# A change to a kernel

A Trainium2 kernel in Tile. Each change is traced through the code before it is run; then its result is given, and at the end why.

## The inputs

From the reference program:

~~~python
D_MODEL = 1024
BATCH = 1
SEQ = 512
DEPTH = 1
DEC_BATCH = 8
DEC_SEQ = 1
PAST_LEN = 2048
PAGE_SIZE = 128
RET_DK = 256
RET_HEADS = D_MODEL // RET_DK
RET_DV = 2 * RET_DK
RET_QK = RET_HEADS * RET_DK
RET_V = RET_HEADS * RET_DV
RET_CHUNK = 128
ROPE_BASE = 10000.0
ATT_GROUPS = ((128, 1), (512, 4), (2048, 16))
N_GROUPS = len(ATT_GROUPS)
ATT_HPG = 4
ATT_HD = 128
ATT_HEADS = N_GROUPS * ATT_HPG
ATT_W = ATT_HEADS * ATT_HD
ATT_OUT = ATT_HPG * ATT_HD
ATT_STREAM_WIN = 128
FFN_HIDDEN = -(-8 * D_MODEL // (3 * 256)) * 256
EPS = 1e-6
IN_WIDTHS = (RET_QK, RET_QK, RET_V, RET_V, ATT_W, ATT_W, ATT_W, D_MODEL, D_MODEL)
IN_TOTAL = sum(IN_WIDTHS)
IN_SPLIT_IDX = tuple(int(c) for c in np.cumsum(IN_WIDTHS)[:-1])
kernel_name = "retnet_longnet_gated_hybrid"
_drawn_inputs = setup_inputs
def setup_inputs(seed: int = 0) -> dict:
    key = jax.random.key(seed)
    ks = jax.random.split(key, 16)
    nrm = jax.random.normal
    f32 = jnp.float32
    return {
        "x_prompt": nrm(ks[0], (BATCH, SEQ, D_MODEL), f32),
        "x_sample": nrm(ks[1], (DEC_BATCH, DEC_SEQ, D_MODEL), f32),
        "state_ret": 0.1 * nrm(ks[2], (DEPTH, DEC_BATCH, RET_HEADS, RET_DK, RET_DV), f32),
        "cache_kv_w128": nrm(ks[3], (DEPTH, DEC_BATCH, min(ATT_GROUPS[0][0], PAST_LEN), 2, ATT_HPG, ATT_HD), f32),
        "cache_kv_w512": nrm(ks[4], (DEPTH, DEC_BATCH, min(ATT_GROUPS[1][0], PAST_LEN), 2, ATT_HPG, ATT_HD), f32),
        "cache_kv_w2048": nrm(ks[5], (DEPTH, DEC_BATCH, min(ATT_GROUPS[2][0], PAST_LEN), 2, ATT_HPG, ATT_HD), f32),
        "ln1_g": 1.0 + 0.02 * nrm(ks[6], (DEPTH, D_MODEL), f32),
        "w_in": nrm(ks[7], (DEPTH, D_MODEL, IN_TOTAL), f32) * D_MODEL ** -0.5,
        "ret_gn_g": 1.0 + 0.02 * nrm(ks[8], (DEPTH, RET_V), f32),
        "w_pa": nrm(ks[9], (DEPTH, RET_V, D_MODEL), f32) * RET_V ** -0.5,
        "w_pb": nrm(ks[10], (DEPTH, ATT_OUT, D_MODEL), f32) * ATT_OUT ** -0.5,
        "w_o": nrm(ks[11], (DEPTH, D_MODEL, D_MODEL), f32) * D_MODEL ** -0.5,
        "ln2_g": 1.0 + 0.02 * nrm(ks[12], (DEPTH, D_MODEL), f32),
        "w_ffn_in": nrm(ks[13], (DEPTH, D_MODEL, 2 * FFN_HIDDEN), f32) * D_MODEL ** -0.5,
        "w_ffn_out": nrm(ks[14], (DEPTH, FFN_HIDDEN, D_MODEL), f32) * FFN_HIDDEN ** -0.5,
        "lnf_g": 1.0 + 0.02 * nrm(ks[15], (D_MODEL,), f32),
    }
def setup_inputs(seed=0):
    import zlib
    import numpy as np
    out = dict(_drawn_inputs(seed))
    spreads = {}
    factors = {'ret_gn_g': 8.0,
     'ln2_g': 4.059,
     'lnf_g': 8.016,
     'cache_kv_w128': 4.132,
     'cache_kv_w512': 4.227,
     'cache_kv_w2048': 4.32}
    for name, (base, spread) in spreads.items():
        noise = np.random.default_rng([zlib.crc32(name.encode()), seed]).standard_normal(out[name].shape)
        drawn = base * np.exp(spread * noise) if base else spread * noise
        out[name] = __import__('jax').numpy.asarray(drawn.astype(out[name].dtype))
    for name, factor in factors.items():
        out[name] = (out[name] * factor).astype(out[name].dtype)
    return out
~~~

## The kernel

This version passes the check below. Parts that the changes do not touch are left out, as marked.

~~~python
from collections import deque
from contextlib import ExitStack
import concourse.bass as bass
import concourse.tile as tile
from concourse import mybir
from concourse._compat import with_exitstack
F32 = mybir.dt.float32
F32R = mybir.dt.float32r
AF = mybir.ActivationFunctionType
ALU = mybir.AluOpType
AX = mybir.AxisListType
PSUM = bass.MemoryType.PSUM
DRAM = bass.MemoryType.DRAM
EPS = 1e-6
T, NS, C, D = 512, 8, 520, 1024
HF, HT = 260, 256
RH, DK, DV = 4, 256, 512
AH, HD = 4, 128
DILS = (1, 4, 16)
NFF = 22
NSUB = 194
GAMMA = [1.0 - 2.0 ** (-5.0 - h) for h in range(RH)]
@with_exitstack
def tile_hybrid_layer(
    ctx: ExitStack,
    tc: tile.TileContext,
    xT, wall, state, ck0, ck1, ck2, vecs, trig, dmat, consts, lnf,
    y_p, y_s, s_p, s_s, kvp0, kvs0, kvp1, kvs1, kvp2, kvs2,
):
    nc = tc.nc
    caches = (ck0, ck1, ck2)
    kvps = (kvp0, kvp1, kvp2)
    kvss = (kvs0, kvs1, kvs2)
    V, A, G_, PE, SP = nc.vector, nc.scalar, nc.gpsimd, nc.tensor, nc.sync
    cpool = ctx.enter_context(tc.tile_pool(name="cpool", bufs=1))
    wpool = ctx.enter_context(tc.tile_pool(name="wpool", bufs=3))
    bpool = ctx.enter_context(tc.tile_pool(name="bpool", bufs=1))
    dpool = ctx.enter_context(tc.tile_pool(name="dpool", bufs=1, space=DRAM))
    pmain = ctx.enter_context(tc.tile_pool(name="pmain", bufs=2, space=PSUM))
    pside = ctx.enter_context(tc.tile_pool(name="pside", bufs=3, space=PSUM))
    ctx.enter_context(tc.manual_schedule())
    def open_pool(name, side):
        return tc.alloc_tile_pool(name=name, bufs=1, side=side, reuse_waits="tile")
    def halves(ap):
        return ap.rearrange("p (f c) -> p f c", f=2)
    def tokv(ap):
        return halves(ap)[:, :, :HT]
    def smpv(ap):
        return halves(ap)[:, :, HT:HF]
    def tcol(t):
        return t + (4 if t >= HT else 0)
    def f32(ap):
        return ap.bitcast(F32)
    rp = open_pool("rp", "right")
    vec = cpool.tile([128, 40], F32, name="vec")
    warm = cpool.tile([128, 1], F32, name="warm")
    G_.memset(warm, 0.0)
    A.dma_start(vec, vecs)
    A.activation(warm, warm, AF.Square)
    xa = rp.tile([128, 4, C], F32, tag="g", name="xa")
    xb = [rp.tile([128, 2, C], F32, tag="st", bufs=4, name=f"xb{i}") for i in range(2)]
    xraw = [xa[:, k, :] for k in range(4)] + [xb[k // 2][:, k % 2, :] for k in range(4)]
    cst = cpool.tile([128, 788], F32, name="cst")
    ident = cst[:, 0:128]
    bones = cst[:, 128:256]
    mask0 = cst[:, 256:512]
    masks = (None, cst[:, 512:640], cst[:, 640:768])
    kdec = cst[:, 768:784].rearrange("p (h j) -> p h j", h=4)
    ones1 = cst[:, 784:785]
    mhalf = cst[:, 785:786]
    g1v, g2v, gfv, gnv = vec[:, 0:8], vec[:, 8:16], vec[:, 16:24], vec[:, 24:40]
    tracks = {"P": deque(), "S": deque()}
    pattern = ["P"]
    tick = [0]
    delayed = []
    def later(n, fn):
        delayed.append([n, fn])
    def run_delayed(all_=False):
        for e in list(delayed):
            e[0] -= 1
            if all_ or e[0] <= 0:
                delayed.remove(e)
                e[1]()
    def step(name):
        q = tracks[name]
        while q:
            try:
                next(q[0])
                return
            except StopIteration:
                q.popleft()
    def pump():
        run_delayed()
        for name in pattern[tick[0] % len(pattern)]:
            step(name)
        tick[0] += 1
    def drain(name=None, all_=True):
        for nm in (name,) if name else ("P", "S"):
            while tracks[nm]:
                run_delayed()
                step(nm)
        if not name:
            run_delayed(True)
    def push(name, gen):
        tracks[name].append(gen)
        return gen
    def finish(name, gen):
        while gen in tracks[name]:
            run_delayed()
            step(name)
    raw, split = {}, {}
    NRAW = 5
    def load_sub(s):
        if s < NSUB:
            raw[s] = wpool.tile([128, 1024], F32, tag="raw", bufs=NRAW, name=f"raw{s}")
            SP.dma_start(raw[s], wall[s])
    def split_sub(s):
        if s >= NSUB or s in split:
            return
        r = raw.pop(s)
        h = wpool.tile([128, 1024], F32R, tag="wh", name=f"wh{s}")
        l = wpool.tile([128, 1024], F32R, tag="wl", name=f"wl{s}")
        A.activation(h, r, AF.Copy)
        split[s] = (h, l)
        def low():
            V.tensor_tensor(l, r, f32(h), op=ALU.subtract)
            load_sub(s + NRAW)
        later(2, low)
    SP.dma_start(xa[:, 0:2, :], xT[:, 0:2, :])
    load_sub(0)
    SP.dma_start(xa[:, 2:4, :], xT[:, 2:4, :])
    SP.dma_start(xb[0], xT[:, 4:6, :])
    SP.dma_start(xb[1], xT[:, 6:8, :])
    A.dma_start(cst, consts)
    tr = rp.tile([128, 2, C], F32, name="tr")
    A.dma_start(tr, trig)
    for i in range(1, NRAW):
        load_sub(i)
    pos = [0]
    def product(pm, n, k, nk, src, fs):
        h, l = split[n // 8]
        j = n % 8
        wh, wl = h[:, j * 128:(j + 1) * 128], l[:, j * 128:(j + 1) * 128]
        xh, xl = src(k)
        for w, x, first, last in ((wh, xh, k == 0, False), (wh, xl, False, False), (wl, xh, False, k == nk - 1)):
            for f in fs:
                PE.matmul(pm[:, f, :HF], w, x[:, f * HF:(f + 1) * HF], start=first, stop=last)
    def unit(nk, src, evac=None):
        pm = pmain.tile([128, 2, 512], F32, tag="pm", name="pm")
# ... lines 150 to 157 left out
        if evac:
            evac(pm[:, :, :HF])
        return pm[:, :, :HF]
    def sbank(name="sp"):
        return pside.tile([128, 512], F32, tag="s", name=name)
    def abank(name="acc"):
        return pside.tile([128, 512], F32, tag="acc", bufs=1, name=name)
    def pe_T(out, in_, n=128):
        PE.transpose(out, in_, ident[:n, :n])
    BL = 65
    def rstd_rows(pool, ssq, rows, ncol, n, tag):
        v = pool.tile([128, 8], F32, tag=tag + "v", bufs=2, name="v")
        V.tensor_scalar(v[:rows, :ncol], ssq, 1.0 / n, EPS, op0=ALU.mult, op1=ALU.add)
        r = pool.tile([128, 8], F32, tag=tag + "r", bufs=2, name="r")
        G_.tensor_tensor(r[:rows, :ncol], v[:rows, :ncol], mhalf[:rows].to_broadcast([rows, ncol]), op=ALU.pow)
        return r
    def bcast_cols(out, r, rows, ncol):
        for j in range(ncol):
            PE.matmul(out[:, j, :], r[:rows, j:j + 1].to_broadcast([rows, 128]), ident[:rows, :rows],
                      start=True, stop=True)
    X0 = bpool.tile([128, 16, C], F32R, tag="bg", name="X0")
    X = bpool.tile([128, 16, C], F32R, tag="bx", name="X")
    def tmp(name="t"):
        return rp.tile([128, C], F32, tag="t", bufs=6, name=name)
    sqs = {}
    ssum = []
    def x0_split(k):
        A.activation(X0[:, k, :], xraw[k], AF.Copy, scale=g1v[:, k:k + 1])
        V.scalar_tensor_tensor(X0[:, 8 + k, :], xraw[k], g1v[:, k:k + 1], f32(X0[:, k, :]), op0=ALU.mult,
                               op1=ALU.subtract)
    def x0_square(k):
        sqs[k] = tmp("sq")
        A.activation(sqs[k], xraw[k], AF.Square)
        if k % 2:
            V.tensor_tensor(sqs[k], sqs[k], sqs[k - 1], op=ALU.add)
            ssum.append(sqs[k])
    x0_split(0)
    h0 = wpool.tile([128, 1024], F32R, tag="wh", name="wh0")
    l0 = wpool.tile([128, 1024], F32R, tag="wl", name="wl0")
    for i in range(2):
        q = slice(512 * i, 512 * i + 512)
        A.activation(h0[:, q], raw[0][:, q], AF.Copy)
        V.tensor_tensor(l0[:, q], raw[0][:, q], f32(h0[:, q]), op=ALU.subtract)
        x0_split(1 + i)
    split[0] = (h0, l0)
    raw.pop(0)
    load_sub(NRAW)
    for k in range(3, 8):
        x0_split(k)
# ... lines 207 to 209 left out
    rs1 = rp.tile([128, C], F32, tag="rs", name="rs1")
    trs = rp.tile([128, 2, C], F32, tag="kth", name="trs")
    def gen_norm1():
        for i in range(4):
            yield
        for i, j in ((0, 1), (2, 3), (0, 2)):
            G_.tensor_tensor(ssum[i], ssum[i], ssum[j], op=ALU.add)
        for i in range(6):
            yield
        sp = sbank()
        for j in range(8):
            PE.matmul(sp[:BL, j:j + 1], ssum[0][:, BL * j:BL * j + BL], ones1, start=True, stop=True)
        yield
        r = rstd_rows(rp, sp[:BL, :8], BL, 8, D, "n1")
        for _ in range(3):
            yield
        sps = (sbank(), sbank())
        for f in range(2):
            bcast_cols(sps[f][:, :HF].rearrange("p (j c) -> p j c", c=BL), r[:, 4 * f:4 * f + 4], BL, 4)
        yield
        for f in range(2):
            V.tensor_copy(rs1[:, f * HF:(f + 1) * HF], sps[f][:, :HF])
        for i in range(2):
            V.tensor_tensor(trs[:, i, :], tr[:, i, :], rs1, op=ALU.mult)
    def gen_xnorm():
        for k in range(8):
            xn = tmp("xn")
            V.scalar_tensor_tensor(xn, xraw[k], g1v[:, k:k + 1], rs1, op0=ALU.mult, op1=ALU.mult)
            A.activation(X[:, k, :], xn, AF.Copy)
            V.tensor_tensor(X[:, 8 + k, :], xn, f32(X[:, k, :]), op=ALU.subtract)
            yield
            yield
    def x0src(k):
        return X0[:, k, :], X0[:, 8 + k, :]
    def xsrc(k):
        return X[:, k, :], X[:, 8 + k, :]
    qm = rp.tile([128, 2, 256], F32, name="qm")
    G_.memset(qm, 0.0)
    SCO = (0, 512, 896, 1152)
    scs = [rp.tile([128, 1408], F32R, name=f"sc{i}") for i in range(2)]
    for i in range(2):
        G_.memset(f32(scs[i][:, 1152:1280]), 0.0)
    vd = [dpool.tile([8, DV], F32, name=f"vd{h}") for h in range(RH)]
    for h in range(RH):
        Dt = rp.tile([128, T], F32, tag="Dt", bufs=1, name="Dt")
        A.dma_start(Dt, dmat[:, h, :])
        tens = {}
        def rot(which):
            st = {}
            t = trs if h == 0 else tr
            cosv, sinv = halves(t[:, 0, :]), halves(t[:, 1, :])
            def ev0(pm):
                a, b = tmp("ra"), tmp("rb")
                V.tensor_tensor(halves(a), pm, cosv, op=ALU.mult)
                V.tensor_tensor(halves(b), pm, sinv, op=ALU.mult)
                st["a"], st["b"] = a, b
            def ev1(pm):
                a, b = st["a"], st["b"]
                full = rp.tile([128, 2, T], F32, tag=which + "T", name=which + "T")
                smp = rp.tile([128, 2, NS], F32, tag=which + "s", bufs=2, name=which + "s")
# ... lines 270 to 272 left out
                V.tensor_tensor(halves(d), pm, cosv, op=ALU.mult)
                for i, (u, w, op) in enumerate(((a, c, ALU.subtract), (b, d, ALU.add))):
                    V.tensor_tensor(halves(full[:, i, :]), tokv(u), tokv(w), op=op)
                    V.tensor_tensor(halves(smp[:, i, :]), smpv(u), smpv(w), op=op)
# ... lines 277 to 280 left out
        def gen_scores(h, tens, Dt):
            kt = [rp.tile([128, 4, DK], F32R, tag="kt" + i, name="kt" + i) for i in "hl"]
# ... lines 283 to 299 left out
            for jp in range(2):
                sp = sbank()
                for i in range(2):
                    for dt in range(2):
                        jb = 2 * jp + i
                        pe_T(sp[:, i * 256 + dt * 128:i * 256 + dt * 128 + 128], k[:, dt, jb * 128:(jb + 1) * 128])
                yield
                for i in range(2):
                    jb = 2 * jp + i
                    A.activation(kt[0][:, jb, :], sp[:, i * 256:(i + 1) * 256], AF.Copy, scale=kdec[:, h, jb:jb + 1])
                yield
                for i in range(2):
                    jb = 2 * jp + i
                    V.scalar_tensor_tensor(kt[1][:, jb, :], sp[:, i * 256:(i + 1) * 256], kdec[:, h, jb:jb + 1],
                                           f32(kt[0][:, jb, :]), op0=ALU.mult, op1=ALU.subtract)
        def gen_vT(h, c, vT, tens):
            yield
            sp = sbank()
            for jb in range(4):
                pe_T(sp[:, jb * 128:(jb + 1) * 128], vT[:, tcol(128 * jb):tcol(128 * jb) + 128])
            yield
            spv = sp.rearrange("p (j c) -> p j c", j=4)
            hi, lo = (v[:, :, c * 128:(c + 1) * 128] for v in tens["v"])
            A.activation(hi, spv, AF.Copy)
            yield
            V.tensor_tensor(lo, spv, f32(hi), op=ALU.subtract)
        def gen_out(h, tens):
            v, kt = tens["v"], tens["kt"]
            three = ((0, 0), (0, 1), (1, 0))
            acc = rp.tile([128, T], F32, tag="ssa", name="ssa")
            for c in range(4):
                sp = sbank()
                for jb in range(4):
                    i0 = min(jb * 128, HT)
                    for x, y in three:
                        PE.matmul(sp[:, i0:], v[x][:, jb, c * 128:(c + 1) * 128], scs[y][:, SCO[jb]:SCO[jb] + T - i0],
                                  start=jb == 0 and x == y, stop=jb == 3 and x == 1)
                    if jb == 0:
                        yield
                yield
                A.activation(tokv(GT[:, 4 * h + c, :]), halves(sp), AF.Copy)
                if c == 0:
                    A.activation(acc, sp, AF.Square)
                else:
                    sq = tmp("sq")
                    A.activation(sq[:, :T], sp, AF.Square)
                    later(2, lambda sq=sq: G_.tensor_tensor(acc, acc, sq[:, :T], op=ALU.add))
            for dt in range(2):
                sp = sbank()
                for jb in range(4):
                    for x, y in three:
                        PE.matmul(sp, kt[x][:, jb, dt * 128:(dt + 1) * 128], v[y][:, jb, :], start=jb == 0 and x == y,
                                  stop=jb == 3 and x == 1)
                    if jb % 2:
                        yield
                sf = tmp("sf")
                A.activation(sf[:, :DV], sp, AF.Copy)
                yield
                later(2, lambda sf=sf, dt=dt: SP.dma_start(s_p[0, 0, h, dt * 128:(dt + 1) * 128, :], sf[:, :DV]))
            sp = sbank()
            for j in range(4):
                PE.matmul(sp[:, j:j + 1], acc[:, j * 128:(j + 1) * 128], ones1, start=True, stop=True)
            yield
            r = rstd_rows(rp, sp[:, :4], 128, 4, DV, "gn")
            yield
            yield
            sp = sbank()
            bcast_cols(sp.rearrange("p (j c) -> p j c", j=4), r, 128, 4)
            yield
            rs = rp.tile([128, T], F32, tag="rs", name="rs")
            A.activation(rs, sp, AF.Copy)
            for c in range(4):
                o = tokv(GT[:, 4 * h + c, :])
                V.scalar_tensor_tensor(o, o, gnv[:, 4 * h + c:4 * h + c + 1], halves(rs), op0=ALU.mult, op1=ALU.mult)
                yield
                G_.tensor_tensor(o, o, tokv(tens["g"][:, c, :]), op=ALU.mult)
                yield
        def gen_sample(h, tens):
            qs, ks, vs = tens["qs"], tens["ks"], tens["vs"]
            sp = sbank()
            for c in range(4):
                pe_T(sp[:NS, c * 128:(c + 1) * 128], vs[:, c, :])
            yield
            vrow = tmp("vrow")
            V.tensor_copy(vrow[:NS, :DV], sp[:NS, :])
            m = qm
            V.tensor_copy(m[:, :, ::33], qs)
            vbs, sts = {}, {}
            def load_state(b):
                if b < NS:
                    sts[b] = rp.tile([128, 2, DV], F32, tag="st", bufs=4, name="st")
                    SP.dma_start(sts[b], state[0, b, h].rearrange("(t p) v -> p t v", p=128))
            def load_v(b):
                if b < NS:
                    vbs[b] = rp.tile([128, DV], F32, tag="vb", bufs=2, name="vb")
                    SP.dma_start(vbs[b], vd[h][b:b + 1, :].to_broadcast([128, DV]))
            kvs = {}
            def outer(i):
                if i < 2 * NS:
                    b, dt = divmod(i, 2)
                    kvs[i] = tmp("kv")
                    A.activation(kvs[i][:, :DV], vbs[b], AF.Copy, scale=ks[:, dt, b:b + 1])
            def store(b):
                SP.dma_start(s_s[0, b, h].rearrange("(t p) v -> p t v", p=128), sts[b])
            for b in range(2):
                load_state(b)
            yield
            SP.dma_start(vd[h], vrow[:NS, :DV])
            load_v(0)
            load_v(1)
            for b in range(2, 4):
                load_state(b)
            acc = abank("oacc")
            for _ in range(6):
                yield
            outer(0)
            yield
            for b in range(NS):
                st = sts[b]
                for dt in range(2):
                    i = 2 * b + dt
                    outer(i + 1)
                    V.scalar_tensor_tensor(st[:, dt, :], st[:, dt, :], GAMMA[h], kvs.pop(i)[:, :DV], op0=ALU.mult,
                                           op1=ALU.add)
                    yield
                load_v(b + 2)
                later(1, lambda b=b: store(b))
                if b % 2:
                    yield
                    for bb in (b - 1, b):
                        for dt in range(2):
                            j = 2 * (bb % 2) + dt
                            PE.matmul(acc[32 * j:32 * j + 32, :], m[:, dt, bb * 32:(bb + 1) * 32], sts[bb][:, dt, :],
                                      start=b == 1, stop=b == NS - 1, tile_position=(0, 32 * j), skip_group_check=True)
                    yield
                    later(2, lambda b=b: (load_state(b + 3), load_state(b + 4)))
            oa = tmp("oa")
            V.tensor_copy(oa[:, :DV], acc)
            yield
            sp = sbank()
            for c in range(4):
                PE.matmul(sp[:, c * 8:(c + 1) * 8], oa[:, c * 128:(c + 1) * 128], bones[:, :NS], start=True, stop=True)
            yield
            os_ = rp.tile([128, 2, 32], F32, tag="os", name="os")
            V.tensor_copy(os_[:, 0, :], sp[:, :32])
            V.tensor_tensor(os_[:, 1, :], os_[:, 0, :], os_[:, 0, :], op=ALU.mult)
            yield
            sp = sbank()
            PE.matmul(sp[:, :32], ones1.to_broadcast([128, 128]), os_[:, 1, :], start=True, stop=True)
            yield
            ss = rp.tile([128, NS], F32, tag="ss", bufs=1, name="ss")
            V.tensor_reduce(ss, sp[:, :32].rearrange("p (c b) -> p b c", c=4), AX.X, ALU.add)
            r = rstd_rows(rp, ss, 128, NS, DV, "gs")
            yield
            yield
# ... lines 455 to 478 left out
        tens["v"] = [rp.tile([128, 4, DV], F32R, tag="v" + i, bufs=1, name="v" + i) for i in "hl"]
        tens["vs"] = rp.tile([128, 4, NS], F32, tag="vs", bufs=2, name="vs")
        for c in range(4):
            def ev_v(pm, c=c):
                vT = tmp("vT")
                if h == 0:
                    V.tensor_tensor(halves(vT), pm, halves(rs1), op=ALU.mult)
                    V.tensor_copy(halves(tens["vs"][:, c, :]), smpv(vT))
                else:
                    A.activation(halves(vT), pm, AF.Copy)
                    V.tensor_copy(halves(tens["vs"][:, c, :]), pm[:, :, HT:HF])
                push("P", gen_vT(h, c, vT, tens))
# ... lines 491 to 495 left out
        if h == 0:
            GT = bpool.tile([128, 16, C], F32, tag="bg", name="GT")
# ... lines 498 to 501 left out
        tens["g"] = rp.tile([128, 4, C], F32, tag="g", bufs=1, name="g")
        tens["gs"] = rp.tile([128, 4, NS], F32, tag="gs", bufs=2, name="gs")
        for c in range(4):
            def ev_g(pm, c=c, tens=tens):
                g = tens["g"][:, c, :]
                A.activation(halves(g), pm, AF.Silu)
                later(1, lambda: V.tensor_copy(halves(tens["gs"][:, c, :]), smpv(g)))
            unit(8, xsrc, ev_g)
    sgp = [None, None]
    SG = {}
    GC = ((0, 1, 2), (3, 4, 5, 6, 7))
    def open_gates(i):
        sgp[i] = open_pool(f"sg{i}", "left")
        n = len(GC[i])
        t = sgp[i].tile([128, 2 * n, C], F32, name=f"SG{i}")
        for j, c in enumerate(GC[i]):
            SG[0, c], SG[1, c] = t[:, j, :], t[:, n + j, :]
    def gate(c, w):
        def ev_gate(pm, s=SG[w, c]):
            A.activation(halves(s), pm, AF.Tanh, scale=0.5)
            later(1, lambda: V.tensor_scalar(s, s, 0.5, 0.5, op0=ALU.mult, op1=ALU.add))
        unit(8, xsrc, ev_gate)
    open_gates(0)
# ... lines 525 to 527 left out
    drain()
    rp.release()
    olp = open_pool("olp", "left")
    OT = olp.tile([128, 2, AH, C], F32R, name="OT")
    sT = olp.tile([128, 3, 3, 128], F32, name="sT")
    G_.memset(sT, 0.0)
    srow = olp.tile([128, 3, 2, 128], F32, name="srow")
    ap = open_pool("ap", "right")
    d0 = [dpool.tile([T, 2], F32, name=f"d0{h}") for h in range(AH)]
    d12 = [dpool.tile([T, 4], F32, name=f"d12{h}") for h in range(AH)]
    qd = [dpool.tile([128, 128], F32, name=f"qd{g}") for g in range(3)]
    def gen_att(g, h, got, head):
        qT, kT, vT = got[0], got[1], got[2]
        vtok = ap.tile([128, 4, HD], F32, tag="vtok", bufs=2, name="vtok")
        ktok = ap.tile([128, 4, HD], F32, tag="ktok", bufs=2, name="ktok")
        stt = head["st0"] if g == 0 else head["st12"]
        o = 2 * (g - 1) if g else 0
        S = ap.tile([128, 4, 256 if g == 0 else 128], F32, tag=f"S{min(g, 1)}", bufs=1 if g == 0 else 2, name="S")
        ng = ap.tile([128, 4], F32, tag="ng", bufs=2, name="ng")
        yield
        yield
        if g == 0:
            for bp in range(2):
                sp = sbank()
                for i in range(2):
                    b = 2 * bp + i
                    lo = 128 if b == 0 else 0
                    PE.matmul(sp[:, i * 256 + lo:(i + 1) * 256], qT[:, b * 128:(b + 1) * 128],
                              kT[:, (b - 1) * 128 + lo:(b + 1) * 128], start=True, stop=True)
                yield
                for i in range(2):
                    b = 2 * bp + i
                    lo = 128 if b == 0 else 0
                    V.tensor_tensor_reduce(S[:, b, lo:], sp[:, i * 256 + lo:(i + 1) * 256], mask0[:, lo:], 1.0, -3e38,
                                           op0=ALU.add, op1=ALU.max, accum_out=stt[:, b, o:o + 1])
        else:
# ... lines 564 to 577 left out
        sp = sbank()
# ... lines 579 to 583 left out
        sp = sbank()
# ... lines 585 to 589 left out
        def kvout():
            for which, t in ((0, ktok), (1, vtok)):
                if g == 0:
                    SP.dma_start(kvps[g][0, 0, :, which, h, :], t[:, 3, :])
                else:
                    SP.dma_start(kvps[g][0, 0, :, which, h, :].rearrange("(i r) d -> i r d", r=4), t)
# ... lines 596 to 598 left out
        for i0 in range(0, len(parts), 4):
            sp = sbank()
            pt = ap.tile([128, 512], F32, tag="pt", bufs=3, name="pt")
# ... lines 602 to 609 left out
        sp = sbank()
# ... lines 611 to 616 left out
    def gen_combine(h, head, after):
        while after in tracks["P"]:
            yield
        st0, st12, O = head["st0"], head["st12"], head["O"]
        n12 = ap.tile([128, 4, 4], F32, tag="n12", name="n12")
        m0 = ap.tile([128, 4, 2], F32, tag="m0", name="m0")
# ... lines 623 to 627 left out
        for _ in range(4):
            yield
        cf = {}
        for nm, a, b in (("n", st0, n12), ("m", m0, st12)):
            ms = (a[:, :, 0:1], b[:, :, 0:1], b[:, :, 2:3])
            ls = (a[:, :, 1:2], b[:, :, 1:2], b[:, :, 3:4])
            M = ap.tile([128, 4, 1], F32, tag="M" + nm, name="M" + nm)
            V.tensor_tensor(M, ms[0], ms[1], op=ALU.max)
            V.tensor_tensor(M, M, ms[2], op=ALU.max)
            E = ap.tile([128, 3, 4, 1], F32, tag="E" + nm, name="E" + nm)
# ... lines 638 to 641 left out
            W = ap.tile([128, 3, 4, 1], F32, tag="W" + nm, name="W" + nm)
# ... lines 643 to 662 left out
        t = ap.tile([128, T], F32, tag="oc", bufs=1, name="oc")
# ... lines 664 to 672 left out
    def gen_srow(g):
        sp = sbank()
# ... lines 675 to 677 left out
        qr = ap.tile([128, 128], F32, tag="qr", bufs=2, name="qr")
        A.activation(qr, sp[:, :128], AF.Copy)
        A.activation(srow[:, g].rearrange("p i c -> p (i c)"), sp[:, 128:384], AF.Copy)
        def out():
            SP.dma_start(qd[g], qr)
            for h in range(AH):
                SP.dma_start(kvss[g][0, :, 0, :, h, :], srow[32 * h:32 * h + 8, g])
        later(3, out)
        yield
    for h in range(AH):
        head = {"st0": ap.tile([128, 4, 2], F32, tag="st0", bufs=2, name="st0"),
                "st12": ap.tile([128, 4, 4], F32, tag="st12", bufs=2, name="st12"),
                "O": ap.tile([128, 3, 4, HD], F32, tag="O", bufs=2, name="O")}
        for g in range(3):
            got = {}
            def ev(pm, i, scale, g=g, h=h, got=got):
                t = ap.tile([128, T], F32, tag="qkv"[i] + "T", bufs=2, name="qkv"[i] + "T")
                if g == 0:
                    A.activation(halves(t), pm[:, :, :HT], AF.Copy, scale=scale)
                else:
                    A.activation(t.rearrange("p (r f i) -> p r f i", r=4, f=2),
                                 pm[:, :, :HT].rearrange("p f (i r) -> p r f i", r=4), AF.Copy, scale=scale)
                V.tensor_scalar(sT[:, g, i, 32 * h:32 * h + 8].rearrange("p (f c) -> p f c", f=2), pm[:, :, HT:HF], scale,
                                None, op0=ALU.mult)
                got[i] = t
# ... lines 703 to 716 left out
    GA = glp.tile([128, 16, C], F32R, name="GA")
    GS = {}
    def gsplit(k, t, i):
        GS[k] = (t[:, i, :], t[:, i + 1, :])
        A.activation(GS[k][0], GT[:, k, :], AF.Copy)
        later(1, lambda: V.tensor_tensor(GS[k][1], GT[:, k, :], f32(GS[k][0]), op=ALU.subtract))
    def gen_gsplit():
        for k in range(8):
            gsplit(k, GA, 2 * k)
            yield
# ... lines 727 to 730 left out
    def gen_satt(sa):
        Pm = sa.tile([128, 3, 1024], F32, name="Pm")
        G_.memset(Pm, 0.0)
        S = sa.tile([128, 3, 128], F32, name="Ss")
        G_.memset(S, 0.0)
        work = [(g, b) for g in range(3) for b in range(0, NS, 2)]
        area = bpool.tile([128, 16 * C], F32, tag="bg", name="area")
        def kvbuf(i, n=4):
            return area[:, i % n * 1024:i % n * 1024 + 1024].rearrange("p (u c) -> p u c", u=2)
        def qbuf(i):
            return area[:, 4096 + i % 3 * 1024:4096 + i % 3 * 1024 + 1024].rearrange("p (u c) -> p u c", u=2)
        pr = area[:, 7168:8192].rearrange("p (u c) -> p u c", u=2)
        def loadkv(i, which):
            if i < len(work):
                g, b = work[i]
                src = caches[g][0, b:b + 2, :, which, :, :].rearrange("b (j d) h e -> d j b (h e)", d=DILS[g])[0]
                SP.dma_start(kvbuf(i, 7 if which else 4), src)
        def loadq(i):
            if i < len(work):
                g, b = work[i]
                for u in range(2):
                    src = bass.AP(tensor=qd[g].tensor, offset=qd[g].offset + (b + u) * 128,
                                  ap=[[0, 128], [32 * 128, 4], [1, 128]])
                    SP.dma_start(qbuf(i)[:, u, :].rearrange("p (h e) -> p h e", h=4), src)
# ... lines 755 to 757 left out
        for _ in range(4):
# ... lines 759 to 769 left out
        ps = sa.tile([128, 3, 128], F32, name="ps")
# ... lines 771 to 774 left out
        for _ in range(3):
            yield
        sp = sbank()
# ... lines 778 to 782 left out
        mx = sa.tile([128, 4], F32, name="mx")
        V.tensor_reduce(mx[:, 0:1], sp[:, :387], AX.X, ALU.max, negate=True)
        Pr = sa.tile([128, 388], F32, name="Pr")
# ... lines 786 to 788 left out
        for _ in range(3):
            yield
        sp = sbank()
# ... lines 792 to 797 left out
        for _ in range(3):
            yield
        acc = abank("sacc")
# ... lines 801 to 809 left out
        o = sa.tile([128, 128], F32, name="so")
# ... lines 811 to 815 left out
        sp = sbank()
# ... lines 817 to 824 left out
    GB = bpool.tile([128, 16, C], F32R, tag="bx", name="GB")
# ... lines 826 to 830 left out
    for c in range(8):
        def ev_a(pm, c=c):
            s = halves(SG[0, c])
            V.tensor_tensor(s, s, pm, op=ALU.mult)
        unit(16, lambda k: GS[k], ev_a)
    drain()
    M = bpool.tile([128, 16, C], F32R, tag="bg", name="M")
    for c in range(8):
        def ev_b(pm, c=c):
            s = halves(SG[1, c])
            V.tensor_tensor(s, s, pm, op=ALU.mult)
            G_.tensor_tensor(SG[0, c], SG[0, c], SG[1, c], op=ALU.add)
            A.activation(M[:, c, :], SG[0, c], AF.Copy)
            later(5, lambda: V.tensor_tensor(M[:, 8 + c, :], SG[0, c], f32(M[:, c, :]), op=ALU.subtract))
        unit(4, lambda k: (OT[:, 0, k, :], OT[:, 1, k, :]), ev_b)
    glp.release()
    sgp[1].release()
# ... lines 848 to 850 left out
    hT = hp.tile([128, 8, C], F32, name="hT")
    rs2 = hp.tile([128, C], F32, name="rs2")
    fp = open_pool("fp", "right")
    X2 = bpool.tile([128, 16, C], F32R, tag="bx", name="X2")
    acc2 = fp.tile([128, C], F32, name="acc2")
    xres = {}
    def ftmp(name):
        return fp.tile([128, C], F32, tag="t", bufs=5, name=name)
    def load_x(c):
        if c < 8:
            xres[c] = fp.tile([128, C], F32, tag="xr", bufs=2, name="xr")
            SP.dma_start(xres[c], xT[:, c, :])
    load_x(0)
    load_x(1)
    for c in range(8):
        def ev_o(pm, c=c):
            h = hT[:, c, :]
            V.tensor_tensor(halves(h), pm, halves(xres[c]), op=ALU.add)
            x2 = ftmp("x2")
            V.tensor_scalar(x2, h, g2v[:, c:c + 1], None, op0=ALU.mult)
            A.activation(X2[:, c, :], x2, AF.Copy)
            later(2, lambda: V.tensor_tensor(X2[:, 8 + c, :], x2, f32(X2[:, c, :]), op=ALU.subtract))
            if c == 0:
                A.activation(acc2, h, AF.Square)
            else:
                sq = ftmp("sq2")
                A.activation(sq, h, AF.Square)
                later(3, lambda: V.tensor_tensor(acc2, acc2, sq, op=ALU.add))
            load_x(c + 2)
        unit(8, lambda k: (M[:, k, :], M[:, 8 + k, :]), ev_o)
    def gen_norm2():
        for _ in range(6):
            yield
        sp = sbank()
# ... lines 885 to 897 left out
    U = [None] * (2 * NFF)
    UA = bpool.tile([128, 16, C], F32R, tag="bg", name="UA")
    UB = fp.tile([128, 28, C], F32R, name="UB")
# ... lines 901 to 904 left out
        def ev_fa(pm, s=s):
            t = ftmp("fa")
            V.tensor_tensor(halves(t), pm, halves(rs2), op=ALU.mult)
            A.activation(t, t, AF.Silu)
            s["a"] = t
        def ev_fb(pm, i=i, s=s):
            t = ftmp("fb")
            V.tensor_tensor(halves(t), pm, halves(rs2), op=ALU.mult)
            V.tensor_tensor(t, t, s["a"], op=ALU.mult)
            A.activation(U[i], t, AF.Copy)
            later(2, lambda: V.tensor_tensor(U[NFF + i], t, f32(U[i]), op=ALU.subtract))
# ... lines 916 to 921 left out
    yt = bpool.tile([128, 4, D], F32, tag="bx", name="yt")
    ys = fp.tile([4, 2, D], F32, name="ys")
    gb = fp.tile([128, D], F32, name="gb")
    SP.dma_start(gb, lnf.to_broadcast([128, D]))
    ssp = fp.tile([128, 4, 8], F32, name="ssp")
    sss = fp.tile([4, 2, 8], F32, name="sss")
    def fin_T(c, f):
        h = hT[:, c, :]
        sp, sp2 = sbank(), sbank()
        for j in range(2):
            o = f * HF + 128 * j
            pe_T(sp[:, j * 128:(j + 1) * 128], h[:, o:o + 128])
        pe_T(sp2[:4, :128], h[:, f * HF + HT:(f + 1) * HF])
        return sp, sp2
    def fin_E(c, f, sp, sp2):
        cs = slice(c * 128, (c + 1) * 128)
        for j in range(2):
            junk = ftmp("junk")
            A.activation(junk[:, :128], sp[:, j * 128:(j + 1) * 128], AF.Square, accum_out=ssp[:, 2 * f + j, c:c + 1])
        junk = ftmp("junk")
        A.activation(junk[:4, :128], sp2[:4, :128], AF.Square, accum_out=sss[:, f, c:c + 1])
        V.tensor_tensor(yt[:, 2 * f:2 * f + 2, cs], sp[:, :256].rearrange("p (j c) -> p j c", j=2),
                        gb[:, cs][:, None, :].to_broadcast([128, 2, 128]), op=ALU.mult)
        V.tensor_tensor(ys[:, f, cs], sp2[:4, :128], gb[:4, cs], op=ALU.mult)
    def gen_final(c):
        for _ in range(5):
            yield
        a = fin_T(c, 0)
        yield
        fin_E(c, 0, *a)
        b = fin_T(c, 1)
        yield
        fin_E(c, 1, *b)
    def fin_out(f):
        s = fp.tile([128, 4], F32, tag="fs", bufs=2, name="fs")
# ... lines 957 to 968 left out
    def usrc(k):
        return U[k], U[NFF + k]
    def ev_f(pm, c, f=None):
        fs = slice(None) if f is None else slice(f, f + 1)
        h = halves(hT[:, c, :])[:, fs]
        V.tensor_tensor(h, pm[:, fs], h, op=ALU.add)
# ... lines 975 to 978 left out
    pm = pmain.tile([128, 2, 512], F32, tag="pm", name="pm")
# ... lines 980 to 998 left out
_OUTS = [(1, 512, 1024), (8, 1, 1024), (1, 1, 4, 256, 512), (1, 8, 4, 256, 512),
         (1, 1, 128, 2, 4, 128), (1, 8, 1, 2, 4, 128), (1, 1, 512, 2, 4, 128), (1, 8, 1, 2, 4, 128),
         (1, 1, 512, 2, 4, 128), (1, 8, 1, 2, 4, 128)]
def _constants(np):
    t = np.arange(T)
    pos = np.concatenate([t[:HT], np.full(4, 2048), t[HT:], np.full(4, 2048)]).astype(np.float32)
    half = DK // 2
    inv = np.power(np.float32(10000.0), -np.arange(half, dtype=np.float32) / np.float32(half)).astype(np.float32)
    ang = (pos[None, :] * inv[:, None]).astype(np.float32).astype(np.float64)
    trig = np.ascontiguousarray(np.stack([np.cos(ang), np.sin(ang)], axis=1).astype(np.float32))
    p = np.arange(128)
    dmat = np.zeros((128, RH, T), np.float64)
    kdec = np.zeros((128, RH, 4), np.float64)
    for h in range(RH):
        diff = t[None, :] - p[:, None]
        dmat[:, h] = np.where(diff >= 0, GAMMA[h] ** np.maximum(diff, 0), 0.0) * DK ** -0.5
        for j in range(4):
            kdec[:, h, j] = GAMMA[h] ** (T - 1 - (128 * j + p)) * DK ** -0.5
    neg = -1e30
    jj = np.arange(256)
    m0 = np.where((jj[None] >= p[:, None]) & (jj[None] <= p[:, None] + 128), 0.0, neg)
    m1 = np.where(p[None] <= p[:, None], 0.0, neg)
    m2 = np.where((p[None] <= p[:, None]) & ((p[:, None] - p[None]) % 4 == 0), 0.0, neg)
    bones = (p[:, None] % 32 == p[None] % 32).astype(np.float64)
    cst = np.concatenate([np.eye(128), bones, m0, m1, m2, kdec.reshape(128, 16), np.ones((128, 1)),
                          np.full((128, 1), -0.5), np.zeros((128, 2))], axis=1).astype(np.float32)
    return trig, dmat.astype(np.float32), np.ascontiguousarray(cst)
def _tiles(w):
    k, n = w.shape
    return w.reshape(k // 128, 128, n // 128, 128).transpose(2, 0, 1, 3)
def _layout(np, i):
    f = {n: np.asarray(i[n]) for n in i}
    w_in = _tiles(f["w_in"][0])
    seq = []
    for h in range(RH):
        seq += [2 * h, 2 * h + 1, 8 + 2 * h, 9 + 2 * h]
        seq += [16 + 4 * h + c for c in range(4)] + [32 + 4 * h + c for c in range(4)]
# ... lines 1036 to 1043 left out
    ffo = [j for c in range(NFF) for j in (c, NFF + c)]
    flat = np.concatenate([x.reshape(-1, 128, 128) for x in
                           (w_in[seq], _tiles(f["w_pa"][0]), _tiles(f["w_pb"][0]), _tiles(f["w_o"][0]), ff[ffo],
                            _tiles(f["w_ffn_out"][0]))])
    wall = np.ascontiguousarray(flat.reshape(NSUB, 8, 128, 128).transpose(0, 2, 1, 3)).reshape(NSUB, 128, 1024)
    xp, xs = f["x_prompt"][0], f["x_sample"][:, 0]
    x = np.concatenate([xp[:HT], xs[:4], xp[HT:], xs[4:]])
    xT = np.ascontiguousarray(x.reshape(C, 8, 128).transpose(2, 1, 0))
    vecs = np.ascontiguousarray(np.concatenate([f["ln1_g"][0].reshape(8, 128).T, f["ln2_g"][0].reshape(8, 128).T,
                                                f["lnf_g"].reshape(8, 128).T, f["ret_gn_g"][0].reshape(16, 128).T], axis=1))
    trig, dmat, cst = _constants(np)
    return {"xT": xT, "wall": wall, "state": f["state_ret"], "ck0": f["cache_kv_w128"], "ck1": f["cache_kv_w512"],
            "ck2": f["cache_kv_w2048"], "vecs": vecs, "trig": trig, "dmat": dmat, "cst": cst,
            "lnf": f["lnf_g"].reshape(1, D)}
def kernel(**inputs):
    import numpy as np
    import concourse.bacc as bacc
    from concourse.bass_utils import run_bass_kernel_spmd
    arrays = _layout(np, inputs)
    nc = bacc.Bacc("TRN2", target_bir_lowering=False, num_devices=1, dynamic_dma_scratch_size=1024)
    args = [nc.dram_tensor(n, a.shape, mybir.dt.from_np(a.dtype), kind="ExternalInput").ap() for n, a in arrays.items()]
    args += [nc.dram_tensor(f"out{i}", s, F32, kind="ExternalOutput").ap() for i, s in enumerate(_OUTS)]
    with tile.TileContext(nc) as tc:
        tile_hybrid_layer(tc, *args)
    r = run_bass_kernel_spmd(nc, [arrays], core_ids=[0])
    return tuple(r.results[0][f"out{i}"] for i in range(len(_OUTS)))
~~~

## The check

Each version is built for the chip and then run in the instruction-level simulator with its race detector on. The run must end, and the outputs must be finite and agree with the reference within bounds. A version can fail by a data race, a semaphore race, a deadlock, NaN or inf, wrong values, a read of memory that it has not written, or a refusal by the build. The simulator fills memory that was never written with NaN and refuses most reads of bytes that still belong to an earlier tile. Tile gives a tile its slot at its first write; tiles of one tag take their slots in the order in which the code first writes them, while other ready work may be reordered; a deadlock over slots is found when the kernel is built.

## Change 1, to the kernel above

~~~diff
--- before.py
+++ after.py
@@ -24,7 +24,7 @@
 def tile_hybrid_layer(
     ctx: ExitStack,
     tc: tile.TileContext,
-    xT, wall, state, ck0, ck1, ck2, vecs, trig, dmat, consts, lnf,
+    xT, wall, state, ck0, ck1, ck2, vecs, trig, dmat, consts, amask, lnf,
     y_p, y_s, s_p, s_s, kvp0, kvs0, kvp1, kvs1, kvp2, kvs2,
 ):
     nc = tc.nc
@@ -58,16 +58,14 @@
     A.dma_start(vec, vecs)
     A.activation(warm, warm, AF.Square)
     xa = rp.tile([128, 4, C], F32, tag="g", name="xa")
-    xb = [rp.tile([128, 2, C], F32, tag="st", bufs=4, name=f"xb{i}") for i in range(2)]
-    xraw = [xa[:, k, :] for k in range(4)] + [xb[k // 2][:, k % 2, :] for k in range(4)]
-    cst = cpool.tile([128, 788], F32, name="cst")
+    xb = [rp.tile([128, C], F32, tag="st", bufs=8, name=f"xb{i}") for i in range(4)]
+    xraw = [xa[:, k, :] for k in range(4)] + xb
+    cst = cpool.tile([128, 276], F32, name="cst")
     ident = cst[:, 0:128]
     bones = cst[:, 128:256]
-    mask0 = cst[:, 256:512]
-    masks = (None, cst[:, 512:640], cst[:, 640:768])
-    kdec = cst[:, 768:784].rearrange("p (h j) -> p h j", h=4)
-    ones1 = cst[:, 784:785]
-    mhalf = cst[:, 785:786]
+    kdec = cst[:, 256:272].rearrange("p (h j) -> p h j", h=4)
+    ones1 = cst[:, 272:273]
+    mhalf = cst[:, 273:274]
     g1v, g2v, gfv, gnv = vec[:, 0:8], vec[:, 8:16], vec[:, 16:24], vec[:, 24:40]
     tracks = {"P": deque(), "S": deque()}
     pattern = ["P"]
@@ -109,7 +107,7 @@
             run_delayed()
             step(name)
     raw, split = {}, {}
-    NRAW = 5
+    NRAW = 4
     def load_sub(s):
         if s < NSUB:
             raw[s] = wpool.tile([128, 1024], F32, tag="raw", bufs=NRAW, name=f"raw{s}")
@@ -126,15 +124,20 @@
             V.tensor_tensor(l, r, f32(h), op=ALU.subtract)
             load_sub(s + NRAW)
         later(2, low)
-    SP.dma_start(xa[:, 0:2, :], xT[:, 0:2, :])
-    load_sub(0)
+    tr = rp.tile([128, 2, C], F32, name="tr")
+    raw[0] = wpool.tile([128, 1024], F32, tag="raw", bufs=NRAW, name="raw0")
+    SP.dma_start(xa[:, 0, :], xT[:, 0, :])
+    SP.dma_start(raw[0][:, :512], wall[0, :, :512])
+    SP.dma_start(xa[:, 1, :], xT[:, 1, :])
     SP.dma_start(xa[:, 2:4, :], xT[:, 2:4, :])
-    SP.dma_start(xb[0], xT[:, 4:6, :])
-    SP.dma_start(xb[1], xT[:, 6:8, :])
-    A.dma_start(cst, consts)
-    tr = rp.tile([128, 2, C], F32, name="tr")
-    A.dma_start(tr, trig)
-    for i in range(1, NRAW):
+    SP.dma_start(raw[0][:, 512:], wall[0, :, 512:])
+    for i in range(4):
+        SP.dma_start(xb[i], xT[:, 4 + i, :])
+    load_sub(1)
+    SP.dma_start(cst, consts)
+    load_sub(2)
+    SP.dma_start(tr, trig)
+    for i in range(3, NRAW):
         load_sub(i)
     pos = [0]
     def product(pm, n, k, nk, src, fs):
@@ -214,14 +217,14 @@
             yield
         for i, j in ((0, 1), (2, 3), (0, 2)):
             G_.tensor_tensor(ssum[i], ssum[i], ssum[j], op=ALU.add)
-        for i in range(6):
+        for i in range(4):
             yield
         sp = sbank()
         for j in range(8):
             PE.matmul(sp[:BL, j:j + 1], ssum[0][:, BL * j:BL * j + BL], ones1, start=True, stop=True)
         yield
         r = rstd_rows(rp, sp[:BL, :8], BL, 8, D, "n1")
-        for _ in range(3):
+        for _ in range(2):
             yield
         sps = (sbank(), sbank())
         for f in range(2):
@@ -243,12 +246,14 @@
         return X0[:, k, :], X0[:, 8 + k, :]
     def xsrc(k):
         return X[:, k, :], X[:, 8 + k, :]
-    qm = rp.tile([128, 2, 256], F32, name="qm")
-    G_.memset(qm, 0.0)
+    om = rp.tile([128, NS, 32], F32, name="om")
+    G_.memset(om, 0.0)
+    G_.memset(om.rearrange("p b m -> p (b m)")[:, ::33], 1.0)
     SCO = (0, 512, 896, 1152)
     scs = [rp.tile([128, 1408], F32R, name=f"sc{i}") for i in range(2)]
     for i in range(2):
         G_.memset(f32(scs[i][:, 1152:1280]), 0.0)
+    rd = [dpool.tile([1, T], F32, name=f"rd{h}") for h in range(RH)]
     vd = [dpool.tile([8, DV], F32, name=f"vd{h}") for h in range(RH)]
     for h in range(RH):
         Dt = rp.tile([128, T], F32, tag="Dt", bufs=1, name="Dt")
@@ -326,7 +331,7 @@
         def gen_out(h, tens):
             v, kt = tens["v"], tens["kt"]
             three = ((0, 0), (0, 1), (1, 0))
-            acc = rp.tile([128, T], F32, tag="ssa", name="ssa")
+            acc = rp.tile([128, T], F32, tag="rs", name="ssa")
             for c in range(4):
                 sp = sbank()
                 for jb in range(4):
@@ -361,13 +366,12 @@
                 PE.matmul(sp[:, j:j + 1], acc[:, j * 128:(j + 1) * 128], ones1, start=True, stop=True)
             yield
             r = rstd_rows(rp, sp[:, :4], 128, 4, DV, "gn")
-            yield
-            yield
-            sp = sbank()
-            bcast_cols(sp.rearrange("p (j c) -> p j c", j=4), r, 128, 4)
-            yield
             rs = rp.tile([128, T], F32, tag="rs", name="rs")
-            A.activation(rs, sp, AF.Copy)
+            yield
+            SP.dma_start(rd[h].rearrange("o (j p) -> p (o j)", p=128), r[:, :4])
+            SP.dma_start(rs, rd[h].to_broadcast([128, T]))
+            for _ in range(4):
+                yield
             for c in range(4):
                 o = tokv(GT[:, 4 * h + c, :])
                 V.scalar_tensor_tensor(o, o, gnv[:, 4 * h + c:4 * h + c + 1], halves(rs), op0=ALU.mult, op1=ALU.mult)
@@ -382,13 +386,11 @@
             yield
             vrow = tmp("vrow")
             V.tensor_copy(vrow[:NS, :DV], sp[:NS, :])
-            m = qm
-            V.tensor_copy(m[:, :, ::33], qs)
             vbs, sts = {}, {}
-            def load_state(b):
-                if b < NS:
-                    sts[b] = rp.tile([128, 2, DV], F32, tag="st", bufs=4, name="st")
-                    SP.dma_start(sts[b], state[0, b, h].rearrange("(t p) v -> p t v", p=128))
+            def load_state(i):
+                if i < 2 * NS:
+                    sts[i] = rp.tile([128, DV], F32, tag="st", bufs=8, name="st")
+                    SP.dma_start(sts[i], state[0, i // 2, h, i % 2 * 128:i % 2 * 128 + 128, :])
             def load_v(b):
                 if b < NS:
                     vbs[b] = rp.tile([128, DV], F32, tag="vb", bufs=2, name="vb")
@@ -399,40 +401,48 @@
                     b, dt = divmod(i, 2)
                     kvs[i] = tmp("kv")
                     A.activation(kvs[i][:, :DV], vbs[b], AF.Copy, scale=ks[:, dt, b:b + 1])
-            def store(b):
-                SP.dma_start(s_s[0, b, h].rearrange("(t p) v -> p t v", p=128), sts[b])
-            for b in range(2):
-                load_state(b)
+            ys = {}
+            def store(i):
+                SP.dma_start(s_s[0, i // 2, h, i % 2 * 128:i % 2 * 128 + 128, :], sts[i])
+                later(6, lambda: load_state(i + 8))
+            def first(i):
+                b = i // 2
+                ys[b] = rp.tile([128, DV], F32, tag="y", bufs=4, name="y")
+                A.activation(ys[b], sts[i], AF.Copy, scale=qs[:, 0, b:b + 1])
+                later(2, lambda: store(i))
+            def second(i):
+                b = i // 2
+                V.scalar_tensor_tensor(ys[b], sts[i], qs[:, 1, b:b + 1], ys[b], op0=ALU.mult, op1=ALU.add)
+                later(2, lambda: store(i))
+            for i in range(2):
+                load_state(i)
             yield
             SP.dma_start(vd[h], vrow[:NS, :DV])
             load_v(0)
             load_v(1)
-            for b in range(2, 4):
-                load_state(b)
+            for i in range(2, 8):
+                load_state(i)
             acc = abank("oacc")
             for _ in range(6):
                 yield
             outer(0)
             yield
-            for b in range(NS):
-                st = sts[b]
-                for dt in range(2):
-                    i = 2 * b + dt
-                    outer(i + 1)
-                    V.scalar_tensor_tensor(st[:, dt, :], st[:, dt, :], GAMMA[h], kvs.pop(i)[:, :DV], op0=ALU.mult,
-                                           op1=ALU.add)
+            for i in range(2 * NS):
+                b, dt = divmod(i, 2)
+                outer(i + 1)
+                V.scalar_tensor_tensor(sts[i], sts[i], GAMMA[h], kvs.pop(i)[:, :DV], op0=ALU.mult, op1=ALU.add)
+                if dt:
+                    load_v(b + 2)
+                later(1, lambda i=i, f=second if dt else first: f(i))
+                yield
+                if i % 8 == 7:
                     yield
-                load_v(b + 2)
-                later(1, lambda b=b: store(b))
-                if b % 2:
                     yield
-                    for bb in (b - 1, b):
-                        for dt in range(2):
-                            j = 2 * (bb % 2) + dt
-                            PE.matmul(acc[32 * j:32 * j + 32, :], m[:, dt, bb * 32:(bb + 1) * 32], sts[bb][:, dt, :],
-                                      start=b == 1, stop=b == NS - 1, tile_position=(0, 32 * j), skip_group_check=True)
+                    for bb in range(b - 3, b + 1):
+                        j = bb % 4
+                        PE.matmul(acc[32 * j:32 * j + 32, :], om[:, bb, :], ys[bb], start=b == 3, stop=b == NS - 1,
+                                  tile_position=(0, 32 * j), skip_group_check=True)
                     yield
-                    later(2, lambda b=b: (load_state(b + 3), load_state(b + 4)))
             oa = tmp("oa")
             V.tensor_copy(oa[:, :DV], acc)
             yield
@@ -533,6 +543,10 @@
     G_.memset(sT, 0.0)
     srow = olp.tile([128, 3, 2, 128], F32, name="srow")
     ap = open_pool("ap", "right")
+    amk = ap.tile([128, 512], F32, name="amk")
+    SP.dma_start(amk, amask)
+    mask0 = amk[:, 0:256]
+    masks = (None, amk[:, 256:384], amk[:, 384:512])
     d0 = [dpool.tile([T, 2], F32, name=f"d0{h}") for h in range(AH)]
     d12 = [dpool.tile([T, 4], F32, name=f"d12{h}") for h in range(AH)]
     qd = [dpool.tile([128, 128], F32, name=f"qd{g}") for g in range(3)]
@@ -855,7 +869,7 @@
     acc2 = fp.tile([128, C], F32, name="acc2")
     xres = {}
     def ftmp(name):
-        return fp.tile([128, C], F32, tag="t", bufs=5, name=name)
+        return fp.tile([128, C], F32, tag="t", bufs=6, name=name)
     def load_x(c):
         if c < 8:
             xres[c] = fp.tile([128, C], F32, tag="xr", bufs=2, name="xr")
@@ -1020,9 +1034,10 @@
     m1 = np.where(p[None] <= p[:, None], 0.0, neg)
     m2 = np.where((p[None] <= p[:, None]) & ((p[:, None] - p[None]) % 4 == 0), 0.0, neg)
     bones = (p[:, None] % 32 == p[None] % 32).astype(np.float64)
-    cst = np.concatenate([np.eye(128), bones, m0, m1, m2, kdec.reshape(128, 16), np.ones((128, 1)),
+    cst = np.concatenate([np.eye(128), bones, kdec.reshape(128, 16), np.ones((128, 1)),
                           np.full((128, 1), -0.5), np.zeros((128, 2))], axis=1).astype(np.float32)
-    return trig, dmat.astype(np.float32), np.ascontiguousarray(cst)
+    amask = np.concatenate([m0, m1, m2], axis=1).astype(np.float32)
+    return trig, dmat.astype(np.float32), np.ascontiguousarray(cst), np.ascontiguousarray(amask)
 def _tiles(w):
     k, n = w.shape
     return w.reshape(k // 128, 128, n // 128, 128).transpose(2, 0, 1, 3)
@@ -1051,9 +1066,9 @@
     xT = np.ascontiguousarray(x.reshape(C, 8, 128).transpose(2, 1, 0))
     vecs = np.ascontiguousarray(np.concatenate([f["ln1_g"][0].reshape(8, 128).T, f["ln2_g"][0].reshape(8, 128).T,
                                                 f["lnf_g"].reshape(8, 128).T, f["ret_gn_g"][0].reshape(16, 128).T], axis=1))
-    trig, dmat, cst = _constants(np)
+    trig, dmat, cst, amask = _constants(np)
     return {"xT": xT, "wall": wall, "state": f["state_ret"], "ck0": f["cache_kv_w128"], "ck1": f["cache_kv_w512"],
-            "ck2": f["cache_kv_w2048"], "vecs": vecs, "trig": trig, "dmat": dmat, "cst": cst,
+            "ck2": f["cache_kv_w2048"], "vecs": vecs, "trig": trig, "dmat": dmat, "cst": cst, "amask": amask,
             "lnf": f["lnf_g"].reshape(1, D)}
 def kernel(**inputs):
     import numpy as np
~~~

### Trace

1. The hunks, in order.
- The signature gains `amask`.
- `xb` becomes four `[128, C]` tiles, tag `st`, bufs 8. `cst` shrinks from 788 to 276 columns and its views are renumbered.
- `NRAW` goes from 5 to 4.
- The opening DMAs are reordered. `raw[0]` is loaded in halves, and `cst` and `tr` move to SP.
- `gen_norm1` has fewer yields.
- `qm` becomes `om [128, NS, 32]`, and DRAM tiles `rd` are added.
- `gen_out`: `acc` takes tag `rs`, and the PE broadcast becomes a DRAM round trip.
- `gen_sample`: state tiles are per half, new tag `y` has bufs 4, and the matmuls are regrouped.
- `amk` is loaded in `ap`, `ftmp` bufs go to 6, and the host arrays follow.

2. Host side. The widths of `cst` are 128+128+16+1+1+2 = 276. That puts `kdec` at 256:272, `ones1` at 272 and `mhalf` at 273, as the views say. `amask` is 256+128+128 = 512, and `amk` slices it 0:256, 256:384, 384:512. The dict order `cst, amask, lnf` matches `consts, amask, lnf`. `_constants` returns four values and four are unpacked.

3. Opening loads. Who writes `raw[0]` before `h0`? Columns 0:512 and 512:1024 come from two DMAs, and both halves of `A.activation(h0[:, q], raw[0][:, q], ...)` are covered. `xa` gets blocks 0, 1 and 2:4, and `xb[0..3]` gets blocks 4..7. `load_sub` is called for 1, 2, then `range(3, 4)` gives 3. `raw.pop(0)` then `load_sub(4)` takes the first slot, whose readers are already issued. Later, `low` of s loads s+4 into the slot of s, after both reads of r. The lookahead lines of `unit` are left out; raw[s] is requested by `low(s-4)`, and `wh`/`wl` have only three slots each.

4. Space, as differences per partition. In the `rp` phase: `cst` -2048, raw -4096, `om` for `qm` -1024, tag `ssa` -2048, tag `y` 4*2048 = +8192. The sum is -1024. Tag `st` stays the same: 8*2080 = 4*4160 = 16640. In the `ap` phase: -2048 - 4096 + 2048 = -4096. In the `fp` phase: -6144 + 2080. No phase grows.

5. Norm 1. Fewer yields only bring `rs1` and `trs` forward in code order. `ssum[0]` is read by PE after the three G adds in code, and Tile orders engines by data. `tr` and `cst` are written by DMAs traced before these reads. Closed.

6. Tag `rs` has one slot (pool bufs=1), with the order `rs1`, then `acc(0)`, `rs(0)`, `acc(1)`, and so on. Could a reader of `rs1` be traced after `acc(0)` is first written, closing a cycle? The printed readers are `gen_norm1`, `gen_xnorm` and `ev_v` at h == 0. `gen_out` reads `tens["v"]`, filled by `gen_vT`, which `ev_v` pushes after its own `rs1` read. All four chunks are needed by c = 0..3 and by `v[y][:, jb, :]`, so `gen_out` belongs behind them on track P. The push itself is left out. Within `gen_out`, the last read of `acc` is the `ones1` matmul, traced before the DMA that first writes `rs`. The last `later(2, ...)` add is followed by the two dt loops with six yields before that matmul. The next head's `acc` comes after the four reads of `rs`.

7. The round trip. `r[:, :4]` holds token j*128+p at [p, j]. `rd[h].rearrange("o (j p) -> p (o j)", p=128)` has offset j*128+p, which merges legally since o is 1. The broadcast then puts token t at column t on every partition, as `bcast_cols` did. The Trainium skill's DMA page says one queue does not order a read behind an earlier write and a semaphore wait is needed. `rd` is a pool tile, so Tile adds that wait for the read after write, exactly the case of `vd[h]` written from `vrow` and broadcast. The destination's last dim steps 128 elements, so the same page's rule gives one descriptor per element: 512 in all, 32 per engine plus one, far under 65,535. The source r is written by G in all 128 rows, columns 0:4. The SP wait depends only on work traced earlier.

8. `om`. Flattened index 33k is row k, column k, for k = 0..7 (the last is 231 of 256). So `om[:, b, b] = 1` and the rest is 0. Both memsets are on Pool with the same partitions, and Tile tracks the overlap.

9. State tiles, assuming one `run_delayed` per S step. Body 0 is step 0. `first(0)` runs before step 1, `store(0)` before step 3 (the new entry is not in the copied list), and `load_state(8)` before step 9. Bodies 1..7 are steps 1..7. After body 7 come two further yields, the matmuls at step 10, and body 8 at step 11. So `sts[8]` exists two steps early. For i = 7 the load comes before step 16, and body 15 is step 18. Would a pattern giving S several steps per tick break this? The pattern assignment is left out, and the printed `["P"]` and `drain` step once per call. More delay calls per step only help. This remains a small doubt.

10. Slot reuse. `load_state(i+8)` takes the slot of i. Its accessors are V's update, the A or V use in `first`/`second`, and `store(i)`, all traced before. The initial load of 8 uses four free slots plus the four of `xb`, whose readers are in `x0_split`, `gen_xnorm` and the squares. At the end, `second(15)` is before step 19 and `store(15)` before step 21; the generator still has many yields, so nothing touches `rp` after its release.

11. `ys`. `first(2b)` writes `sts*qs[:,0,b]`, and `second(2b+1)` adds the other half. `second(7)` is before step 8 and the matmuls are at step 10. `ys[4]` is first written before step 12, when slot 0's matmul is issued. `second(15)` comes before step 19 and its matmuls at step 21. `qs` is now read late like `ks`, from the same bufs=2 scheme. `outer(i+1)` at i=3 needs `vbs[2]`, loaded at i=1; at i=15 it is guarded.

12. PSUM. At b == 3, bb 0..3 write quadrants 0..3 with start; at b == 7, bb 4..7 add without it. By the Trainium skill's PSUM page, clearing is per bank and quadrant, so one quadrant's start leaves the others alone. Quadrant j holds rows j and j+4 plus zeros, all 128 rows written. `bones[:, :NS]` sums p%32 == b over the quadrants, giving the full output for each sample. Operands are plain F32 with K 128, M 32 and N 512, one bank.

13. Masks. `SP.dma_start(amk, amask)` is traced before any `gen_att`, and `mask0[:, lo:]` reads written columns. `amk` waits on the released `rp` tiles, whose accessors all lie before the drain. Left-out uses of `masks` outside the attention generator cannot be judged.

14. No fault follows from the printed lines. The riskiest new access is the `sts[i+8]` reuse with its delay chain, closed by the three extra yields at `i % 8 == 7` and `later(6, ...)` placed after `store`. Next is the `rd` round trip, closed by Tile's tracking of DRAM tiles. The forecast is that the version passes, with the residue in the left-out pattern and push order.

Verdict before the run: it passes the check (chance of passing: 84 in 100).

### Result

The version passed the check.

## Why change 1 passed

A near version was refused by the build:

~~~text
ValueError: I-1053: Engine Pool is invalid for TensorScalarPtr instruction. Must be DVE. A scalar_tensor_tensor runs only on the Vector engine (DVE), and the compiler refuses the program. Use nc.vector.scalar_tensor_tensor
  line 91, in pump: run_delayed()
  line 81, in run_delayed: e[1]()
  line 437, in <lambda>: later(1, lambda b=b: second(b))
  line 411, in second: G_.scalar_tensor_tensor(ys[b], sts[b][:, 1, :], qs[:, 1, b:b + 1], ys[b], op0=ALU.mult, op1=ALU.add)
~~~

From that version to this one (the hunks that bear on the fault; 6 others are left out):

~~~diff
--- before.py
+++ after.py
@@ -402,20 +402,25 @@
                     kvs[i] = tmp("kv")
                     A.activation(kvs[i][:, :DV], vbs[b], AF.Copy, scale=ks[:, dt, b:b + 1])
-            def store(b):
-                SP.dma_start(s_s[0, b, h].rearrange("(t p) v -> p t v", p=128), sts[b])
             ys = {}
-            def store(b):
-                SP.dma_start(s_s[0, b, h].rearrange("(t p) v -> p t v", p=128), sts[b])
-                load_state(b + 3)
-            def second(b):
-                G_.scalar_tensor_tensor(ys[b], sts[b][:, 1, :], qs[:, 1, b:b + 1], ys[b], op0=ALU.mult, op1=ALU.add)
-                later(1, lambda: store(b))
-            for b in range(2):
-                load_state(b)
+            def store(i):
+                SP.dma_start(s_s[0, i // 2, h, i % 2 * 128:i % 2 * 128 + 128, :], sts[i])
+                later(6, lambda: load_state(i + 8))
+            def first(i):
+                b = i // 2
+                ys[b] = rp.tile([128, DV], F32, tag="y", bufs=4, name="y")
+                A.activation(ys[b], sts[i], AF.Copy, scale=qs[:, 0, b:b + 1])
+                later(2, lambda: store(i))
+            def second(i):
+                b = i // 2
+                V.scalar_tensor_tensor(ys[b], sts[i], qs[:, 1, b:b + 1], ys[b], op0=ALU.mult, op1=ALU.add)
+                later(2, lambda: store(i))
+            for i in range(2):
+                load_state(i)
             yield
             SP.dma_start(vd[h], vrow[:NS, :DV])
             load_v(0)
             load_v(1)
-            load_state(2)
+            for i in range(2, 8):
+                load_state(i)
             acc = abank("oacc")
             for _ in range(6):
@@ -423,18 +428,13 @@
             outer(0)
             yield
-            for b in range(NS):
-                st = sts[b]
-                ys[b] = rp.tile([128, DV], F32, tag="y", bufs=4, name="y")
-                for dt in range(2):
-                    i = 2 * b + dt
-                    outer(i + 1)
-                    V.scalar_tensor_tensor(st[:, dt, :], st[:, dt, :], GAMMA[h], kvs.pop(i)[:, :DV], op0=ALU.mult,
-                                           op1=ALU.add)
-                    if dt:
-                        A.activation(ys[b], st[:, 0, :], AF.Copy, scale=qs[:, 0, b:b + 1])
-                    yield
-                load_v(b + 2)
-                later(1, lambda b=b: second(b))
-                if b % 4 == 3:
+            for i in range(2 * NS):
+                b, dt = divmod(i, 2)
+                outer(i + 1)
+                V.scalar_tensor_tensor(sts[i], sts[i], GAMMA[h], kvs.pop(i)[:, :DV], op0=ALU.mult, op1=ALU.add)
+                if dt:
+                    load_v(b + 2)
+                later(1, lambda i=i, f=second if dt else first: f(i))
+                yield
+                if i % 8 == 7:
                     yield
                     yield
~~~

The new `second` could most easily have broken on engine choice. It folds the upper half of each state into `ys[b]`, and the line that keeps it legal is `V.scalar_tensor_tensor(ys[b], sts[i], qs[:, 1, b:b + 1], ys[b], op0=ALU.mult, op1=ALU.add)`. The near version issued the same arithmetic as `G_.scalar_tensor_tensor(...)` from `later(1, lambda b=b: second(b))`. Its build stopped there: "Engine Pool is invalid for TensorScalarPtr instruction. Must be DVE".

The deciding rule comes from the message: a `scalar_tensor_tensor` runs only on the Vector engine. All operands there are SBUF tiles, so the ban on Pool access to PSUM is not involved. The other Pool calls in the printed lines are `memset` and `tensor_tensor`, which this message does not concern.

The refusal gave no program, so the near version's slot order and numerics were not run.

In this version the half-tile rotation also holds. `load_state(i + 8)` is traced after `store(i)`; `sts[8]` is requested before S step 9 and used at step 11. The `ys` slots are read by the matmuls at step 10, before `ys[4]` is written before step 12. These counts assume one delay call per S step, since the later assignments of `pattern` are left out.

On a chip. No chip run of this version is shown, and a pass in the simulator leaves that open.

The trace in hindsight. The forecast was right. Steps 9 to 12 decided it, by running the state, `ys` and quadrant order by hand; the delay counts (store before step 3, load before step 9, body 8 at step 11) and the byte sums recount as stated. The gap is that no step checked the engine of `second`, although that is where the near version failed; step 11 traced its data only. Step 9's doubt over the unseen `pattern` and step 6's over the unseen push order are settled for the simulator by the pass, as is step 13's over left-out uses of `masks`. Those three rested on left-out lines.

To carry over. When a change adds a `scalar_tensor_tensor` or moves one between engines, check that it is issued on `nc.vector`: the build refuses it on Pool even when every operand is in SBUF.
